# A change to a kernel

A Trainium2 kernel in raw Bass. Each change is traced through the code before it is run; then its result is given, and at the end why.

## The inputs

From the reference program:

~~~python
D_MODEL = 1024
BATCH = 1
SEQ = 256
DEPTH = 2
DEC_BATCH = 8
DEC_SEQ = 4
PAST_LEN = 1024
PAGE_SIZE = 128
N_EVEN = (DEPTH + 1) // 2
N_ODD = DEPTH // 2
HEAD_DIM = 64
N_Q_HEADS = 8
N_KV_HEADS = 2
Q_PER_KV = N_Q_HEADS // N_KV_HEADS
ROT_DIM = HEAD_DIM // 4
ROPE_THETA = 500000.0
N_IDX_HEADS = 4
IDX_DIM = 64
TOPK_MAX = 256
Q_BLOCK = 128
ATTN_DIM = N_Q_HEADS * HEAD_DIM
KV_DIM = N_KV_HEADS * HEAD_DIM
CONV_DIM = D_MODEL // 2
CONV_W = 3
IN_EVEN_SIZES = (ATTN_DIM, KV_DIM, KV_DIM, N_IDX_HEADS * IDX_DIM, IDX_DIM, N_IDX_HEADS, CONV_DIM, CONV_DIM, CONV_DIM)
IN_EVEN_DIM = sum(IN_EVEN_SIZES)
IN_EVEN_SPLITS = tuple(int(c) for c in np.cumsum(IN_EVEN_SIZES)[:-1])
OUT_EVEN_DIM = ATTN_DIM + CONV_DIM
RWKV_HEAD = 64
RWKV_HEADS = D_MODEL // RWKV_HEAD
LORA_W = 64
LORA_A = 64
LORA_G = 128
GN_EPS = 64e-5
D_FF = 2816
N_EXPERTS = 8
TOP_K_EXPERTS = 2
RMS_EPS = 1e-6
kernel_name = 'dsa_shortconv_rwkv7_moe_step'
~~~

## The kernel

This version passes the check below. Parts that the changes do not touch are left out, as marked.

~~~python
from contextlib import ExitStack
import numpy as np
import concourse.bass as bass
from concourse import mybir
F32 = mybir.dt.float32
I32 = mybir.dt.int32
U32 = mybir.dt.uint32
ALU = mybir.AluOpType
ACT = mybir.ActivationFunctionType
AX = mybir.AxisListType
P = 128
D = 1024
KC = D // P
TP = 256
NB, TS = 8, 4
NS = NB * TS
T = TP + NS
TILES = ((0, 128), (128, 128), (256, NS))
# ... lines 19 to 26 left out
NE = 8
RH = 16
POOL_ROWS = 48
CH = 64
NCH = TP // CH
CAP = 96
# ... lines 33 to 58 left out
def constants():
# ... lines 60 to 63 left out
    c["ones"] = np.ones((P, P))
# ... lines 65 to 74 left out
    cos, sin = np.ones((P, T)), np.zeros((P, T))
    for h in (0, HD):
        for half in (0, 8):
# ... lines 78 to 82 left out
    c["causal_new"] = np.where(p // NS <= p % TS, 0.0, NEG)[:, None] * np.ones((1, TS))
# ... lines 84 to 103 left out
    c["before"] = p[:, None] < p[None, :]
# ... lines 105 to 129 left out
def slots_of_weights(inputs):
# ... lines 131 to 141 left out
    for q in range(FC // 2):
        for i, (n, half) in enumerate((n, half) for n in ("ffn_gate", "ffn_up") for half in range(2)):
            tiles[f"gu{q}_{i}"] = turned(of(n)[512 * half:512 * half + 512, 256 * q:256 * q + 256])
    for half in range(2):
# ... lines 146 to 157 left out
    for i, t in enumerate(tiles.values()):
# ... lines 159 to 165 left out
def build(nc, I, O):
    LAST = NE - 1
    expert_rows = nc.dram_tensor("expert_rows", (LAST * CAP, D), F32, kind="Internal").ap()
# ... lines 169 to 183 left out
    def sem(name):
        return ctx.enter_context(nc.semaphore(name))
    ring = [sbt(f"ring{i}", [P, SLOT]) for i in range(RING)]
    cst = sbt("cst", [P, NCOL])
    C = {k: cst[:, a:b] for k, (a, b) in COL.items()}
# ... lines 189 to 193 left out
    bk = [nc.alloc_psum_tensor(f"bk{i}", [P, 512], F32) for i in range(8)]
# ... lines 195 to 296 left out
    quarter = lambda c: slice(32 * (c % 4), 32 * (c % 4) + 32)
# ... lines 298 to 304 left out
    HEADS = [P, 2, 2, KC]
    L = sbt("L", HEADS + [CH], at=starts["t1"])
    Y = sbt("Y", HEADS + [CH], at=starts["cum"])
    X = sbt("X", HEADS + [CH], at=starts["aT"])
    M = sbt("M", HEADS + [CH], at=starts["mx"])
    Cj = [sbt(f"Cj{i}", HEADS + [CH], at=starts[n]) for i, n in enumerate(("lwT", "cumx"))]
# ... lines 311 to 344 left out
    pick = sbt("pick", [P, 3, CAP])
    xe = sbt("xe", [P, KC, CAP])
    ye = sbt("ye", [CAP, D])
# ... lines 348 to 351 left out
    xr = sbt("xr", [P, 3, D])
# ... lines 353 to 364 left out
    sel = sbt("sel", [P, 3, NE])
    comb = sbt("comb", [P, 3, NE])
    gates = sbt("gates", [P, 3, 2])
    NIT = NE * (T // CAP)
    rank = sbt("rank", [P, 3, NIT + NE])
    share = sbt("share", [P, 3, NIT])
    blocks_f = sbt("blocks_f", [1, 8])
    row_ss = sbt("row_ss", [P, 3, 2])
# ... lines 373 to 375 left out
    N_BLK = T // CAP
# ... lines 377 to 382 left out
    row_no = sbt("row_no", [CAP, NE], U32)
    free_rows = sbt("free_rows", [P, NE * N_BLK])
    row_no_f = sbt("row_no_f", [CAP, NE])
    in_slot = sbt("in_slot", [P, 3, NE * CAP], at=starts["xT"])
    assert ends["in_slot"] <= starts["ms"]
    slot_no = sbt("slot_no", [P, P], at=starts["xT"])
    slot_mine = sbt("slot_mine", [CAP, NE, 32], at=starts["pick"])
    assert ends["slot_mine"] <= starts["xe"]
    assert ends["got"] <= starts["ms"]
    blocks = sbt("blocks", [1, 1], I32)
    ssf = sbt("ssf", [P, 3])
    give = sbt("give", [P, 3, CAP], at=starts["rs"])
    giveT = sbt("giveT", [CAP, T], at=starts["ms"])
    part_at = (SBUF_END - 2 * 4 * PART, SBUF_END - 4 * PART, starts["ring0"])
    assert place[0] <= part_at[0] and starts["gT"] + 4 * KC * T <= part_at[0]
    assert starts["y_rows"] + 4 * 3 * D <= SBUF_END and ends["gst2"] <= SBUF_END
    parts = [sbt(f"part{i}", [P, PART], at=part_at[i]) for i in range(3)]
    OUT_0 = 7
    OUT_1 = OUT_0 + 2
    N_OUT = OUT_1 + 1 + 3
    SCATTER = ((0, 0), (0, 1), (1, 0), (1, 1), (2, 0), (2, 1))
    MIXED = 6 * KC
    DONE_AT = (2, 4, 6)
    ident_in, x_in, cst_in, vec_in, x2_in = (
        sem(n + "_then_pieces") for n in ("ident_in", "x_in", "cst_in", "vec_in", "x2_in"))
# ... lines 408 to 413 stand in the diff
    sq_ok, ssq_mm, ms_ok, sd_ok, xn_ok = sem("sq_ok"), sem("ssq_mm"), sem("ms_ok"), sem("sd_ok"), sem("xn_ok")
    job_mm, job_ok = sem("job_mm"), sem("job_ok")
    iw_ok = sem("iw_ok")
    rot_mm, rope_ok, rope_pool = sem("rot_mm"), sem("rope_ok"), sem("rope_pool")
    qs_ok = sem("qs_ok")
    turn_mm, turn_ok = sem("turn_mm"), sem("turn_ok")
    temp_out, vnew_in = sem("temp_out"), sem("vnew_in_then_pieces7")
    ids_in = sem("ids_in")
    ik_in, k_in = ([sem(f"{n}_in{g}") for g in range(2)] for n in ("ik_then_v_then_tokens", "k_then_token"))
    kT_mm, kT_ok, qk_mm, qk_ok = sem("kT_mm"), sem("kT_ok"), sem("qk_mm"), sem("qk_ok")
    ikT_mm, ikT_ok, idx_mm, idx_ok = sem("ikT_mm"), sem("ikT_ok"), sem("idx_then_row_mm"), sem("idx_then_in_slot_ok")
    sel_ok, spread_mm, att_ok = sem("sel_then_row_ok"), sem("spread_mm"), sem("att_ok")
    exps_ok, ps_ok, psT_mm, psT_ok = sem("exps_ok"), sem("ps_ok"), sem("psT_mm"), sem("psT_ok")
    pvs_mm, pvs_ok = sem("pvs_mm"), sem("pvs_ok")
    ip_mm, ip_ok = sem("ip_mm"), sem("ip_ok")
    sp_mm, sp_ok, shift_ok, expp_ok = sem("sp_mm"), sem("sp_ok"), sem("shift_ok"), sem("expp_ok")
    pp_ok, ppT_mm, ppT_ok, pvp_mm, pvp_ok = sem("pp_ok"), sem("ppT_mm"), sem("ppT_ok"), sem("pvp_mm"), sem("pvp_ok")
    conv_ok = sem("conv_ok")
    omp_mm, omp_ok = sem("omp_mm"), sem("omp_ok")
    om_mm, om_ok = sem("om_mm"), sem("om_ok")
    gu_mm, silu_ok, hid_ok, down_mm, down_ok = sem("gu_mm"), sem("silu_ok"), sem("hid_ok"), sem("down_mm"), sem("down_ok")
    low_then_xx, scaled_mix_then_ye, lh_mm, lh_ok = (sem(n) for n in ("low_then_xx", "scaled_mix_then_ye", "lh_mm", "lh_ok"))
    el_ok, mask_ok, cum_ok, e_ok, kf_ok = (sem(n) for n in ("el_ok", "mask_ok", "cum_ok", "e_ok", "kf_ok"))
# ... lines 437 to 445 left out
    tk_mm, tk_ok, lg_mm, gx_ok, sel2_ok = (sem(n) for n in ("tk_mm", "tk_ok", "lg_mm", "gx_ok", "sel2_ok"))
    rt_in, rank_mm, blocks_ok = sem("rt_in"), sem("rank_mm"), sem("blocks_ok")
    pick_ok, xe_mm, xe_ok, gt_mm, gt_ok = (sem(n) for n in ("pick_ok", "xe_mm", "xe_ok", "gt_mm", "gt_ok"))
# ... lines 449 to 459 left out
    small_at = {n: i + 1 for i, n in enumerate(("rs", "iw", "iw_s", "isum", "quota", "heads", "out"))}
    done_at = {n: i + 1 for i, n in enumerate(("ones", "pages", "mean", "ms0", "cos", "rs2", "iq_s", "iw_s", "sum0", "sum1", "counts",
# ... lines 462 to 466 left out
    for j, (n, cols) in enumerate(IN_JOBS):
# ... lines 468 to 473 left out
    for half in range(2):
# ... lines 475 to 477 left out
    for i, n in enumerate("wag"):
        plan.add(n + "1", P, KC * LOW[i], scaled_mix_then_ye, KC * (i + 1))
    for i, n in enumerate("wag"):
        plan.add(n + "2", LOW[i], SLOT, job_mm, NIN + KC * (i + 1))
    for i, m in enumerate((1, 0, 2)):
# ... lines 483 to 487 left out
    for n, it in enumerate(plan.items):
# ... lines 489 to 506 left out
        half = int(name[-1])
# ... lines 508 to 515 left out
        def link(ins):
            count[0] += 1
            ins.then_inc(s, 1)
            eng.wait_ge(s, count[0])
        return link
    mm = nc.tensor.matmul
    def half_(i):
        return slice(HD * i, HD * i + HD)
# ... lines 524 to 546 left out
    bank_of = {n: GRP[(20 + i) % 3] for i, n in enumerate(DELTA)}
    bank_of["c2"] = bank_of["c3"] = bank_of["c1"]
    counted = lambda names: {n: i + 1 for i, n in enumerate(names)}
# ... lines 550 to 580 left out
    def rms_act(act, n, src, square):
        for c in range(KC):
            nc.scalar.activation(square[:, c], src[:, c], ACT.Square).then_inc(sq_ok, 1)
        act.wait_ge(ms_ok, n + 1)
        nc.scalar.activation(rs[:], ms[:], ACT.Sqrt).then_inc(sd_ok, 1)
    def rms_pe(pe, n, square, bank):
        pe.wait_ge(xn_ok, (n + 1) * (KC + 1))
        mm(bk[bank][:, 0:T], C["ones"], square[:, 0], start=True, stop=True).then_inc(ssq_mm, 1)
    def rms_factor(dve, link, n, bank=0):
# ... lines 590 to 601 left out
    def _(sp):
        HEAD_COLS = COL["ones"][1]
# ... lines 604 to 606 left out
        def matrix_load(n):
            name, rows_, cols_, freed_by, value = plan.items[n]
            sp.dma_start(ring[n][0:rows_, 0:cols_], I["weights"][n, 0:rows_, 0:cols_]).then_inc(slot_in[n], 16)
# ... lines 610 to 614 left out
        for n, (name, rows_, cols_, freed_by, value) in enumerate(plan.items):
# ... lines 616 to 628 left out
            sp.dma_start(slot[0:rows_, 0:cols_], I["weights"][n, 0:rows_, 0:cols_]).then_inc(slot_in[n % RING], 16)
# ... lines 630 to 671 left out
    def _(pe):
# ... lines 673 to 741 left out
        mm(bk[6][:, 0:T], C["ones"], sq0[:, 0], start=True, stop=True)
        for i, (t0, tn) in enumerate(TILES):
            last = mm(bk[7][0:tn, i:i + 1], sq0[:, 0, t0:t0 + tn], C["ones"][:, 0:1], start=True, stop=True)
# ... lines 745 to 753 left out
        for i, (t0, tn) in enumerate(TILES):
            last = nc.tensor.transpose(bk[4][0:tn, 8 * i:8 * i + NIH], iwT[:, t0:t0 + tn], C["ident"][0:NIH, 0:NIH])
# ... lines 756 to 807 left out
        for i, (t0, tn) in enumerate(TILES):
            for m, part in enumerate((rp[:, RK], raw[:, 8], rp[:, RIK])):
                last = nc.tensor.transpose(bk[1 + i][0:tn, m * P:(m + 1) * P], part[:, t0:t0 + tn], C["ident"])
# ... lines 811 to 862 left out
        def out_prompt(ks):
            if ks[0] >= 4:
                pe.wait_ge(conv_ok, ks[0] - 3)
            for c in range(KC):
                w = weights(pe, n0 + c)[:, :].rearrange("p (k n) -> p k n", k=KC)
                for k in ks:
# ... lines 869 to 956 left out
        for half in range(2):
# ... lines 958 to 970 left out
        def down_products(i, ks):
            pe.wait_ge(scaled_mix_then_ye, KC * (i + 1))
            for k in ks:
# ... lines 974 to 1050 left out
        for j in range(1, 6):
# ... lines 1052 to 1057 left out
            for p2 in range(2):
                pe.wait_ge(m_ok, 2 * (j - 1) + p2 + 1)
                pe.wait_ge(x_ok, 2 * (j - 1) + p2 + 1)
                product(4 * (j - 1) + 2 + p2, p2, X, M, 1).then_inc(lv_mm, 1)
# ... lines 1062 to 1071 left out
        def turn_s(src, rows_):
            for hp in range(KC):
                last = nc.tensor.transpose(bk[6 + hp // 4][0:rows_, (hp % 4) * P:(hp % 4 + 1) * P], src[:, hp],
# ... lines 1075 to 1095 left out
        for p2 in range(2):
# ... lines 1097 to 1106 left out
            if p2 == 0:
                turned_s(pe, "G")
                for hp in range(KC):
                    for par in range(2):
                        r = slice(HD * par, HD * par + NS)
# ... lines 1112 to 1118 left out
        def small(lhs, rhs):
            for hp in range(KC):
                for par in range(2):
                    r = slice(HD * par, HD * par + NS)
# ... lines 1123 to 1139 left out
        for i, (name, before) in enumerate((("B0", "A1"), ("B1", "W0"), ("K0", "W1"), ("K1", "B0"))):
            turned(pe, before)
# ... lines 1142 to 1167 left out
        for half in range(2):
# ... lines 1169 to 1183 left out
        for n, name in enumerate(("D01", "D23")):
# ... lines 1185 to 1249 left out
        for hp in range(KC):
            for par in range(2):
                r = slice(HD * par, HD * par + NS)
# ... lines 1253 to 1293 left out
        def turn_y(c, i):
            t0, tn = TILES[i]
            if i < 2:
                return nc.tensor.transpose(bk[yT_bank(c)][:, t0:t0 + tn], y_rows[:, i, c * P:(c + 1) * P], C["ident"])
            r = slice(NS * (c // 2), NS * (c // 2) + NS)
            return nc.tensor.transpose(bk[yT_bank(c)][:, t0:t0 + tn], y_s[r, P * (c % 2):P * (c % 2) + P], C["ident"][r, r])
# ... lines 1300 to 1318 left out
        def projected(c):
            if c == 4:
                pe.wait_ge(tk_ok, 3)
            pe.wait_ge(om_ok, KC + c + 1)
            for i, (t0, tn) in enumerate(TILES):
                last = nc.tensor.transpose(bk[i][0:tn, P * (c % 4):P * (c % 4) + P], xT[:, c, t0:t0 + tn], C["ident"])
                if c % 4 == 3:
                    last.then_inc(tk_mm, 1)
            pe.wait_ge(xn_ok, 2 * KC + 2 + c + 1)
            mm(bk[3][0:NE, 0:T], w_rt[:, c], x_g[:, c % 2], start=c == 0, stop=c == KC - 1).then_inc(lg_mm, 1)
# ... lines 1329 to 1331 left out
            pe.wait_ge(slot_in[(n0 + c) % RING], landed[n0 + c])
            w = ro[c][:, :].rearrange("p (k n) -> p k n", k=KC)
            for k in range(KC):
                if c == 0:
                    pe.wait_ge(*oT_at[k])
                last = mm(bk[OUT_BANK(c)][:, 0:T], w[:, k], gT[:, k], start=k == 0, stop=k == KC - 1)
            last.then_inc(om_mm, 1)
            if c == 1:
                pe.wait_ge(s_ok, 4)
                turned(pe, "c3")
                for hp in range(KC):
                    last = nc.tensor.transpose(bk[bank_of["c3"][hp // 4]][0:HD, (hp % 4) * P:(hp % 4 + 1) * P],
                                               Sp[:, 1, hp], C["ident"])
                last.then_inc(turn_mm, 1)
            if c == 2:
                pe.wait_ge(turn_ok, 4)
                pe.wait_ge(rt_in, 32)
                projected(0)
            if c >= 2:
                projected(c - 1)
        projected(KC - 1)
        n0 += KC
        pe.wait_ge(gn_dve, gd_at["lgT"])
        for i, (t0, tn) in enumerate(TILES):
# ... lines 1356 to 1370 stand in the diff
            for i in range(3):
                in_parts = xr[:, i].rearrange("p (k q d) -> p q k d", k=KC, q=4)
                for g in range(3):
                    for q in range(4):
                        last = mm(gate_bk[g // 2][32 * q:32 * q + 32, 256 * (g % 2):256 * (g % 2) + 256],
                                  pick[:, i, 32 * g:32 * g + 32], in_parts[:, q],
                                  start=i == 0 and g != 1, stop=i == 2, skip_group_check=True)
            last.then_inc(xe_mm, 1)
        def token_of_slot(blk):
            pe.wait_ge(in_slot_ok, blk + (IDX_OK + 1))
            for i in range(3):
                slots = in_slot[:, i].rearrange("p (e g s) -> p g e s", g=3, s=32)
                for g in range(3):
                    last = mm(down_bk[0][32 * g:32 * g + 32, 0:NE * 32], token_no[:, i], slots[:, g], start=i == 0, stop=i == 2)
            last.then_inc(row_mm, 1)
        def scatter(blk, g):
            i, half = SCATTER[g]
            if g == 0:
                pe.wait_ge(gt_ok, blk + 1)
                pe.wait_ge(ye_ok, blk * (2 * NE) + 2 * NE)
            if g == 1:
                pe.wait_ge(scaled_mix_then_ye, blk * (2 * NE) + MIXED + 2 * NE)
            if g >= 3:
                pe.wait_ge(sc_ok, blk * 6 + 6 + g - 2)
            t0, tn = TILES[i]
            for q in range(tn // 32):
                at = 32 * (q + half * (i == 2))
                last = mm(up_bk[g % 3][at:at + 32, :], giveT[:, t0 + 32 * q:t0 + 32 * q + 32],
                          ye[:, 512 * half:512 * half + 512], start=True, stop=True)
            last.then_inc(sc_mm, 1)
        def piece(blk, e, ph, i):
            landed_, base, step = piece_in(PART_OF[ph], i)
            pe.wait_ge(landed_, blk * (2 * NE * step) + (base + step * (2 * e + ph // 3 + 1)))
        def widen(blk, e, ph, banks, done, before_k):
            for k in range(KC):
                before_k(k)
                piece(blk, e, ph, k)
                for g in range(3):
                    for c in range(4):
                        last = mm(banks[g][32 * c:32 * c + 32, 0:FQ], xe[:, k, 32 * g:32 * g + 32],
                                  parts[PART_OF[ph]][:, FH * k + FQ * c:FH * k + FQ * c + FQ],
                                  start=k == 0, stop=k == KC - 1)
                    if k == KC - 1:
                        last.then_inc(done, 1)
                if k < KC - 1:
                    last.then_inc(piece_use, 1)
        def narrow(blk, e, ph, half):
            for m in range(NM):
                for i in range((D * m) // FH + (m > 0), (D * m + D - 1) // FH + 1):
                    piece(blk, e, ph, i)
                for g in range(3):
                    if m == 0:
                        pe.wait_ge(hid_ok, blk * (6 * NE) + FC + 6 * e + 3 * half + g + 1)
                    for q in range(4):
                        last = mm(down_bk[g // 2][32 * q:32 * q + 32, 256 * (g % 2):256 * (g % 2) + 256],
                                  hidT[:, half, g, 32 * m:32 * m + 32],
                                  parts[PART_OF[ph]][:, D * m + 256 * q:D * m + 256 * q + 256],
                                  start=half == 0 and m == 0 and g != 1, stop=half == 1 and m == NM - 1,
                                  skip_group_check=True)
                if m < NM - 1:
                    last.then_inc(piece_use, 1)
# ... lines 1432 to 1439 stand in the diff
                    pe.wait_ge(sc_ok, blk * 6 + 6)
            def gate1_k(k):
                if k == 0:
                    pe.wait_ge(silu_ok, blk * (6 * NE) + FC + 6 * e + 3)
            def up1_k(k):
                if k == 0:
                    pe.wait_ge(hid_ok, blk * (6 * NE) + FC + 6 * e + 3)
            widen(blk, e, 0, gate_bk, gu_mm, gate0_k)
            widen(blk, e, 1, up_bk, up_mm, up0_k)
            if e == 0:
                token_of_slot(blk)
            widen(blk, e, 2, gate_bk, gu_mm, gate1_k)
            widen(blk, e, 3, up_bk, up_mm, up1_k)
            if e:
                pe.wait_ge(ye_ok, blk * (2 * NE) + 2 * e)
                pe.wait_ge(scaled_mix_then_ye, blk * (2 * NE) + MIXED + 2 * e)
            else:
                pe.wait_ge(row_ok, blk * 3 + (SEL_OK + 1))
            narrow(blk, e, 4, 0)
            if e == LAST:
                pe.wait_ge(silu_ok, blk * (6 * NE) + FC + 6 * e + 6)
                pe.wait_ge(pick_ok, blk + 2)
                for i, (t0, tn) in enumerate(TILES):
# ... lines 1463 to 1473 stand in the diff
            for g in range(6):
                scatter(blk, g)
    @block.scalar
    def _(act):
        act.wait_ge(small_dve, done_at["ones"])
        nc.scalar.copy(rstd[:], ss[:])
        act.dma_start(pg_rep[:], I["pages"]).then_inc(ids_in, 16)
        act.dma_start(vecT[:], I["vectors"]).then_inc(vec_in, 16)
        for c in range(KC):
            act.wait_ge(xT_in[c // 4], 16)
            nc.scalar.activation(sq0[:, c], xT[:, c], ACT.Square).then_inc(ss_ok, 1)
        def in_raw(j):
            act.wait_ge(job_mm, j + 1)
            if j == 0:
                nc.scalar.copy(raw[0:HD, 0], bk[1][0:HD, 0:T])
                nc.scalar.copy(raw[HD:P, 0], bk[1][0:HD, 0:T])
                nc.scalar.copy(iwT[:], bk[1][HD:HD + NIH, 0:T]).then_inc(job_ok, 1)
            else:
                nc.scalar.copy(raw[:, j], bk[1 + j % 3][:, 0:T]).then_inc(job_ok, 1)
        def ikeys(bs):
            for b in bs:
                act.wait_ge(ikT_mm, b + 1)
                nc.scalar.copy(ikeysT[:, b], bk[(0, 5)[b % 2]][:]).then_inc(ikT_ok, 1)
# ... lines 1497 to 1500 left out
        def exps(i):
            n = P * (i + 1)
            act.wait_ge(shift_ok, i + 1)
            for h in range(NQ):
                nc.scalar.activation(probs[:, i, h, 0:n], probs[:, i, h, 0:n], ACT.Exp, bias=mxp[:, i, h:h + 1],
                                     accum_out=smp[:, i, h:h + 1]).then_inc(expp_ok, 1)
# ... lines 1507 to 1521 left out
        for i, (t0, tn) in enumerate(TILES):
# ... lines 1523 to 1530 left out
        for i, (t0, tn) in enumerate(TILES):
# ... lines 1532 to 1575 left out
        for g in range(2):
            act.wait_ge(att_ok, 2 * (g + 1))
            nc.scalar.activation(att_s[:, g], att_s[:, g], ACT.Exp, bias=mxs[:, g:g + 1],
                                 accum_out=sms[:, g:g + 1]).then_inc(exps_ok, 1)
# ... lines 1580 to 1598 left out
        for c in range(KC):
            act.wait_ge(down_ok, c + 1)
            nc.scalar.activation(sq2[:, c], xT[:, c], ACT.Square).then_inc(sq_ok, 1)
        act.wait_ge(ms_ok, 2)
        nc.scalar.activation(rs[:], ms[:], ACT.Sqrt).then_inc(sd_ok, 1)
        for i, (r, f) in enumerate(((HD, ACT.Tanh), (HD, ACT.Copy), (P, ACT.Sigmoid))):
# ... lines 1605 to 1636 left out
        nc.scalar.activation(sqk[:, 0:4], t1[:, 0:4], ACT.Square).then_inc(sqk_ok, 1)
# ... lines 1638 to 1640 left out
        nc.scalar.activation(sqk[:, 4:8], t1[:, 4:8], ACT.Square).then_inc(sqk_ok, 1)
# ... lines 1642 to 1680 left out
        for par in range(2):
            r = slice(HD * par, HD * par + NS)
# ... lines 1683 to 1688 left out
        for i, name in enumerate(("B0", "B1", "K0", "K1")):
# ... lines 1690 to 1721 left out
        for par in range(2):
            r = slice(HD * par, HD * par + NS)
# ... lines 1724 to 1729 left out
        def square(i, ready, value):
            act.wait_ge(ready, value)
            src, dst = (y_s, gsq_s) if i == 2 else (y_rows[:, i], gsq[:, i])
            nc.scalar.activation(dst, src, ACT.Square).then_inc(gn_act, 1)
# ... lines 1734 to 1739 left out
            for odd in range(2):
                last = nc.scalar.copy(Ss[:, hp, HALF_NB * odd:HALF_NB * odd + HALF_NB], bk[K_BANKS[hp][odd]][:, 0:HALF_NB])
            last.then_inc(sm_act, 1)
        square(0, gn_pool, gp_at["c0"])
        square(2, gn_dve, gd_at["c2"])
        new_state(0)
        square(1, gn_dve, gd_at["c1"])
        new_state(1)
        root(0)
        root(2)
        new_state(2)
        new_state(3)
        root(1)
        for hp in range(4, KC):
            new_state(hp)
        for j, c in enumerate(ON_POOL):
            act.wait_ge(yT_mm, c + 1)
            w_ = VEC["rwkv_ln_w"] + c
            nc.scalar.activation(z[:, j], bk[yT_bank(c)][:, 0:T], ACT.Copy, scale=vecT[:, w_:w_ + 1]).then_inc(gn_act, 1)
        act.wait_ge(turn_mm, 4)
        for i in range(2):
            last = nc.scalar.copy(st_rows[:, 8 * i:8 * i + 8].rearrange("p h k -> p (h k)"), bk[bank_of["c3"][i]][0:HD, :])
        last.then_inc(turn_ok, 1)
# ... lines 1763 to 1776 stand in the diff
        for i, (t0, tn) in enumerate(TILES):
            last = nc.scalar.activation(gates[0:tn, i, 1:2], gates[0:tn, i, 1:2], ACT.Exp)
        last.then_inc(gx_ok, 1)
        gate_bk, down_bk = bk[0:3], bk[6:8]
        def expert(blk, e):
            for half in range(2):
                for g in range(3):
                    n = 6 * e + 3 * half + g
                    act.wait_ge(gu_mm, blk * (6 * NE) + FC + n + 1)
                    if n >= 3:
                        act.wait_ge(hid_ok, blk * (6 * NE) + FC + n - 2)
                    nc.scalar.activation(sg2[:, g], gate_bk[g][:, 0:FQ], ACT.Silu).then_inc(silu_ok, 1)
            act.wait_ge(down_mm, blk * (2 * NE) + FC + 2 * e + 2)
            if e:
                act.wait_ge(rows_out, blk * (16 * LAST) + 16 * e)
            for half in range(2):
                q = 2 * half
                for g in range(3):
                    last = nc.scalar.copy(ye[32 * g:32 * g + 32, 256 * q:256 * q + 256],
                                          down_bk[g // 2][32 * q:32 * q + 32, 256 * (g % 2):256 * (g % 2) + 256])
                last.then_inc((ye_ok, scaled_mix_then_ye)[half], 1)
            if e < LAST:
                act.wait_ge(ye_ok, blk * (2 * NE) + 2 * e + 2)
                act.wait_ge(scaled_mix_then_ye, blk * (2 * NE) + MIXED + 2 * e + 2)
                act.dma_start(expert_rows[CAP * e:CAP * e + CAP, :], ye[:]).then_inc(rows_out, 16)
        act.wait_ge(blocks_ok, 1)
        n_blocks = act.value_load(blocks[0:1, 0:1], min_val=1, max_val=T // CAP)
# ... lines 1804 to 1808 left out
        for i, (t0, tn) in enumerate(TILES):
            act.wait_ge(sc_ok, n_blocks * 6 + DONE_AT[i])
            nc.scalar.activation(y_out[0:tn, i], acc[0:tn, i], ACT.Square, accum_out=ssf[0:tn, i:i + 1]).then_inc(sq_ok, 1)
# ... lines 1812 to 1816 left out
    def _(dve):
        link = chained(dve, dve_chain)
        V = nc.vector
# ... lines 1820 to 1861 left out
        def prompt_scores(i):
# ... lines 1863 to 1869 left out
            link(V.tensor_reduce(mxp[:, i], probs[:, i, :, 0:n], AX.X, ALU.max))
# ... lines 1871 to 1877 left out
        for g in range(2):
            r = slice(HD * g, HD * g + HD)
# ... lines 1880 to 1887 left out
        V.tensor_reduce(iw_s[:], iw_w[:], AX.X, ALU.add).then_inc(small_dve, 1)
# ... lines 1889 to 1941 left out
        link(V.tensor_reduce(thr[0:NS, :], turned_[0:NS, :], AX.X, ALU.min))
# ... lines 1943 to 1948 left out
        V.tensor_reduce(count[:, 0:1], left[:], AX.X, ALU.add)
        V.tensor_reduce(count[:, 1:2], equal[:], AX.X, ALU.add)
# ... lines 1951 to 1966 left out
        for g in range(2):
# ... lines 1968 to 1976 left out
            link(V.tensor_reduce(mxs[:, g:g + 1], att_s[:, g], AX.X, ALU.max))
# ... lines 1978 to 1983 left out
        gain1 = vecT[:, VEC["norm_ffn_even"]:VEC["norm_ffn_even"] + KC].unsqueeze(2)
        dve.wait_ge(omp_ok, 1)
        for c in range(KC):
            V.tensor_tensor(xn1[:, c, 0:TP], xT[:, c, 0:TP], gain1[:, c].broadcast_to([P, TP]), ALU.mult)
# ... lines 1988 to 2007 left out
        V.tensor_tensor(xn1[:, :, TP:T], xT[:, :, TP:T], gain1.broadcast_to([P, KC, NS]), ALU.mult).then_inc(xn_ok, KC)
        dve.wait_ge(sq_ok, KC)
# ... lines 2010 to 2024 left out
        for half in range(2):
# ... lines 2026 to 2034 left out
            if half == 0:
                dve.wait_ge(sq_ok, KC + 4)
                link(V.tensor_tensor(sq2[:, 0:2], sq2[:, 0:2], sq2[:, 2:4], ALU.add))
                dve.wait_ge(out_done, 16 * OUT_0)
                for i, m in enumerate((1, 4, 5)):
                    r, at, v_ = LORA_RANK[i], LORA_COL[i], VEC["mu"] + KC * m
                    w = weights(dve, index_of("wag"[i] + "1"))[:, 0:KC * r].rearrange("p (k n) -> p k n", k=KC)
                    mu = vecT[:, v_:v_ + KC].unsqueeze(2).broadcast_to([P, KC, r])
                    link(V.tensor_tensor(wS[:, :, at:at + r], w, mu, ALU.mult))
                    V.tensor_tensor(wS[:, :, at + r:at + 2 * r], wS[:, :, at:at + r], w, ALU.subtract).then_inc(scaled_mix_then_ye, KC)
        dve.wait_ge(sq_ok, 2 * KC)
# ... lines 2046 to 2049 left out
        for i, r in enumerate(LORA_RANK):
            dve.wait_ge(lh_mm, i + 1)
            a = slice(0, r)
            b, b_bank = (a, 0) if i == 2 else (slice(r, 2 * r), 5 + i)
# ... lines 2054 to 2057 left out
        V.tensor_tensor(xn2[:], xg2[:, :, 0:T], rs[:].unsqueeze(1).broadcast_to([P, KC, T]), ALU.mult).then_inc(low_then_xx, 1)
# ... lines 2059 to 2073 left out
        for c in range(4):
            r = quarter(c)
            V.tensor_copy(head_of[r].rearrange("p h a v -> p (h a) v"),
                          C["ident"][r, 32 * c + 12:32 * c + 16].unsqueeze(2).broadcast_to([32, 4, HD]))
# ... lines 2078 to 2113 left out
        def turned_pass(p2):
            V.transpose(X[:, p2, 0].rearrange("p h t -> p (h t)"), Y[:, p2, 0].rearrange("p h t -> p (h t)"))
            for a in range(2):
                last = V.transpose(X[half_(1 - a), p2, 1].rearrange("p h t -> p (h t)"),
                                   Y[half_(a), p2, 1].rearrange("p h t -> p (h t)"))
            last.then_inc(x_ok, 1)
        per_head = lambda x, n=KC: x.unsqueeze(1).broadcast_to([P, n, x.shape[1]])
# ... lines 2121 to 2162 left out
        for par in range(2):
            V.tensor_tensor(Ys[half_(par)], banked(6 + par)[half_(par), :, 0:NS],
                            C["level0T"][half_(par), 0:NS].unsqueeze(1).broadcast_to([HD, KC, NS]), ALU.mult)
            last = V.tensor_tensor(Gs[half_(par)], banked(6 + par)[half_(par)],
                                   C["sample_mask"][half_(par)].unsqueeze(1).broadcast_to([HD, KC, 2 * NS]), ALU.mult)
# ... lines 2168 to 2171 left out
        for p2 in range(2):
# ... lines 2173 to 2179 left out
            if p2 == 0:
                dve.wait_ge(sm_mm, sm_at["L"])
                for par in range(2):
                    r = slice(HD * par, HD * par + NS)
                    last = V.tensor_tensor(Cs[r], bk[6 + par][r, 0:KC * NS].rearrange("p (h t) -> p h t", h=KC),
                                           C["levels"][r, CH:CH + NS].unsqueeze(1).broadcast_to([NS, KC, NS]), ALU.mult)
# ... lines 2186 to 2190 left out
        for par in range(2):
            r = slice(HD * par, HD * par + NS)
            last = V.tensor_tensor(Ys[r], bk[6 + par][r, 0:KC * NS].rearrange("p (h t) -> p h t", h=KC), Ys[r], ALU.add)
        last.then_inc(sm_dve, 1)
        for i, name in enumerate(("B0", "B1", "K0", "K1")):
# ... lines 2196 to 2210 left out
        def carried(i, c, half):
            h = slice(4 * half, 4 * half + 4)
            V.tensor_tensor(FT[:, c - 1, h, 0:CH], banked4(i)[:, :, 0:CH], per_head(C["ident64"], 4), ALU.add)
            return V.tensor_tensor(FT[:, c - 1, h, CH:P], banked4(i)[:, :, CH:P], AR[:, h, TP + CH * c:TP + CH * c + CH], ALU.add)
        for half in range(2):
# ... lines 2216 to 2221 left out
        decay = lambda c: PC[:, :, c:c + 1].broadcast_to([P, KC, HD])
# ... lines 2223 to 2245 left out
        per_value = lambda x: x.unsqueeze(2).broadcast_to([P, x.shape[1], HD])
# ... lines 2247 to 2251 left out
        def mean(i):
            link(V.tensor_reduce(gn_of(gst, i), gn_rows[i], AX.X, ALU.add))
# ... lines 2254 to 2257 left out
        def variance(i):
            dve.wait_ge(gn_act, ga_at[f"q{i}"])
            link(V.tensor_reduce(gn_of(gst2, i), gn_sq[i], AX.X, ALU.add))
# ... lines 2261 to 2268 left out
        for par in range(2):
            r = slice(HD * par, HD * par + NS)
# ... lines 2271 to 2278 left out
        for par in range(2):
            r = slice(HD * par + NS, HD * par + 2 * NS)
# ... lines 2281 to 2308 left out
        V.memset(xr[:, 2], 0.0)
        V.memset(lg[:], 0.0)
        V.memset(rank[:], -1.0)
        V.memset(share[:], 0.0)
        V.memset(row_ss[:], 1.0).then_inc(gn_dve, 1)
        dve.wait_ge(gn_dve, gd_at["cleared"])
        for c in range(KC):
            dve.wait_ge(om_mm, KC + c + 1)
            V.tensor_tensor(xT[:, c], xT[:, c], bk[OUT_BANK(c)][:, 0:T], ALU.add).then_inc(om_ok, 1)
            dve.wait_ge(om_ok, KC + c + 1)
            if c >= 2:
                dve.wait_ge(lg_mm, c - 1)
            g_ = VEC["norm_ffn_odd"] + c
            V.tensor_scalar(x_g[:, c % 2], xT[:, c], vecT[:, g_:g_ + 1], None, ALU.mult).then_inc(xn_ok, 1)
        dve.wait_ge(lg_mm, KC)
        V.tensor_copy(lgT[:], bk[3][0:NE, 0:T]).then_inc(gn_dve, 1)
        dve.wait_ge(lg_mm, KC + 1)
        V.tensor_copy(lg[:, 0:2].rearrange("p i e -> p (i e)"), bk[3][:, T:T + 2 * NE])
        link(V.tensor_copy(lg[0:NS, 2], bk[3][0:NS, T + 2 * NE:T + 3 * NE]))
        for i in range(3):
            last = V.max(top_v[:, i], lg[:, i])
        link(last)
        for i in range(3):
            last = V.max_index(top_i[:, i], top_v[:, i], lg[:, i])
        link(last)
        link(V.tensor_copy(top_f[:], top_i[:]))
        slots3 = C["slots"][:, 0:NE].unsqueeze(1).broadcast_to([P, 3, NE])
# ... lines 2336 to 2342 stand in the diff
        dve.wait_ge(sd_ok, 3)
        link(V.reciprocal(ssf[:], ssf[:]))
        V.tensor_tensor(gates[:, :, 1], gates[:, :, 1], ssf[:], ALU.mult).then_inc(gx_ok, 1)
        up_bk, down_bk = bk[3:6], bk[6:8]
        up_bk, down_bk = bk[3:6], bk[6:8]
        def picks():
            for i in range(3):
                last = V.tensor_scalar(pick[:, i], C["slots"][:, 1:CAP + 1], rank[:, i, 0:1], ssf[:, i:i + 1],
# ... lines 2351 to 2364 stand in the diff
            for q in range(4):
                for g in range(3):
                    row = xr[32 * g:32 * g + 32, j].rearrange("p (k q d) -> p q k d", k=KC, q=4)
# ... lines 2368 to 2374 stand in the diff
                mine = rank[:, i, bass.ds(blk * NE + 1, NE)].unsqueeze(2).broadcast_to([P, NE, CAP])
                last = V.tensor_tensor(in_slot[:, i].rearrange("p (e s) -> p e s", e=NE), numbers, mine, ALU.is_equal)
            last.then_inc(in_slot_ok, 1)
        def rows_of_slots(blk):
            dve.wait_ge(row_mm, blk + (IDX_MM + 1))
            for g in range(3):
                r = slice(32 * g, 32 * g + 32)
                last = V.tensor_tensor(slot_mine[r], bk[6][r, 0:NE * 32].rearrange("p (e s) -> p e s", e=NE),
                                       C["ident"][r, r].unsqueeze(1).broadcast_to([32, NE, 32]), ALU.mult)
            last.then_inc(row_ok, 1)
            dve.wait_ge(row_ok, blk * 3 + (SEL_OK + 1))
            V.tensor_reduce(row_no_f[:], slot_mine[:], AX.X, ALU.add).then_inc(row_ok, 1)
            dve.wait_ge(row_ok, blk * 3 + (SEL_OK + 2))
            V.tensor_copy(row_no[:], row_no_f[:]).then_inc(row_ok, 1)
        def gives(blk, e):
            for i, (t0, tn) in enumerate(TILES):
                r = slice(0, tn)
                last = V.tensor_scalar(give[r, i], C["slots"][r, 1:CAP + 1], rank[r, i, bass.ds(blk * NE + e, 1)],
                                       share[r, i, bass.ds(blk * NE + e, 1)], ALU.is_equal, ALU.mult)
            return last
        def rows_in(blk, first, last_):
            for n in range(first, last_):
                i, j = n // 2, n % 2
                tn = TILES[i][1]
# ... lines 2399 to 2403 left out
        def add_rows(blk):
            dve.wait_ge(spot_then_rows, blk * 7 + 7)
            for g in range(6):
                i, half = SCATTER[g]
                tn = TILES[i][1]
# ... lines 2409 to 2420 left out
                dve.wait_ge(hp_ok, blk * (6 * NE) + n + 1)
                V.transpose(hidT[:, half, g], hp[:, g]).then_inc(hid_ok, 1)
        def expert(blk, e):
            if e == LAST:
                rows_in(blk, 0, 4)
            hidden(blk, e, 0)
            if e == 0:
                rows_of_slots(blk)
            if e == LAST:
                gives(blk, e).then_inc(pick_ok, 1)
                rows_in(blk, 4, 6)
            hidden(blk, e, 1)
            rows_turned(blk, e)
            if e == LAST:
                dve.wait_ge(gt_mm, blk + 1)
                V.tensor_copy(giveT[:], bk[2][0:CAP, 0:T]).then_inc(gt_ok, 1)
            if e:
                dve.wait_ge(rows_out, blk * (16 * LAST) + 16 * e)
            dve.wait_ge(down_mm, blk * (2 * NE) + FC + 2 * e + 2)
            for half in range(2):
                q = 2 * half + 1
                for g in range(3):
                    last = V.tensor_copy(ye[32 * g:32 * g + 32, 256 * q:256 * q + 256],
# ... lines 2444 to 2458 stand in the diff
            V.tensor_scalar(token_no[:, i], C["ones"][:, 0:32], row_ss[:, 0, 0:1], float(P * i), ALU.mult, ALU.add)
        for b in range(1, T // CAP):
            V.tensor_scalar(rank[:, 0:2, NE * b:NE * b + NE], rank[:, 0:2, 0:NE], -float(CAP * b), None, ALU.add)
            last = V.tensor_scalar(rank[0:NS, 2, NE * b:NE * b + NE], rank[0:NS, 2, 0:NE], -float(CAP * b), None, ALU.add)
        V.tensor_tensor(comb[:], hot1[:], rank[:, :, 0:NE], ALU.mult)
        link(V.tensor_tensor(lg[:], hot2[:], rank[:, :, 0:NE], ALU.mult))
        V.tensor_reduce(pos[:, :, 0], comb[:], AX.X, ALU.add)
        V.tensor_scalar(kept[:], top_f[:, :, 0:2], LAST - 0.5, None, ALU.is_lt)
        link(V.tensor_reduce(pos[:, :, 1], lg[:], AX.X, ALU.add))
        link(V.scalar_tensor_tensor(first_row[:], top_f[:, :, 0:2], float(CAP), pos[:], ALU.mult, ALU.add))
        by_block = lambda x, b: x[:, 6 * b:6 * b + 6].rearrange("p (i j) -> p i j", i=3)
        for b in range(N_BLK):
            last = V.scalar_tensor_tensor(by_block(weight, b), pos[:], float(CAP * b), kept[:], ALU.is_gt, ALU.mult)
        link(last)
        for b in range(N_BLK):
            last = V.scalar_tensor_tensor(by_block(weight, b), pos[:], float(CAP * b + CAP), by_block(weight, b),
                                          ALU.is_le, ALU.mult)
        link(last)
        for b in range(N_BLK):
            last = V.scalar_tensor_tensor(by_block(spot, b), first_row[:], -float(CAP * b + 1), by_block(weight, b),
                                          ALU.add, ALU.mult)
        link(last)
        dve.wait_ge(gx_ok, 2)
        link(V.tensor_scalar(gates[:, :, 0], gates[:, :, 1], 1.0, None, ALU.add))
# ... lines 2483 to 2486 left out
        V.tensor_tensor(hot1[:], hot1[:], gates[:, :, 0:1].broadcast_to([P, 3, NE]), ALU.mult)
        link(V.tensor_tensor(hot2[:], hot2[:], gates[:, :, 1:2].broadcast_to([P, 3, NE]), ALU.mult))
        link(V.tensor_tensor(comb[:], hot1[:], hot2[:], ALU.add))
        for b in range(T // CAP):
# ... lines 2491 to 2494 left out
        V.tensor_copy(blocks_f[0:1, 3:4], blocks_f[0:1, 1:2]).then_inc(sc_ok, 6)
        dve.wait_ge(blocks_ok, 1)
        n_blocks = dve.value_load(blocks[0:1, 0:1], min_val=1, max_val=T // CAP)
# ... lines 2498 to 2505 left out
        for i, (t0, tn) in enumerate(TILES):
            of_tile = ssf[0:tn, i:i + 1]
            dve.wait_ge(sq_ok, 2 * KC + 7 + i)
# ... lines 2509 to 2514 left out
    def _(pool):
        link = chained(pool, pool_chain)
# ... lines 2517 to 2543 left out
        for g in range(2):
            r = slice(HD * g, HD * g + HD)
# ... lines 2546 to 2608 left out
        for j in range(1, 6):
            if j == 2:
                pool.wait_ge(rr_ok, 1)
            for p2 in range(2):
                if j >= 3:
                    pool.wait_ge(lv_mm, 4 * (j - 3) + p2 + 1)
                G_.tensor_tensor(Cj[j % 2][:, p2].rearrange("p a h t -> p (a h) t"), L[:, p2].rearrange("p a h t -> p (a h) t"),
                                 C["levels"][:, j * CH:(j + 1) * CH].unsqueeze(1).broadcast_to([P, 2 * KC, CH]),
# ... lines 2617 to 2621 left out
        for a in range(2):
            new = news(BK, a).rearrange("p c (b t) -> p c b t", b=NB)
            last = G_.tensor_tensor(new, new, PS[:].unsqueeze(3).broadcast_to([P, KC, NB, TS]), ALU.mult)
        last.then_inc(sm_pool, 1)
        pool.wait_ge(sm_act, sa_at["B"])
        for hp in range(KC):
            G_.tensor_tensor(BKm[:, hp], BKs[:, hp].unsqueeze(1).broadcast_to([P, NB, HD]),
                             C["sample_row"].unsqueeze(2).broadcast_to([P, NB, HD]), ALU.mult).then_inc(sm_pool, 1)
        pool.wait_ge(sm_mm, sm_at["E"])
        for hp in range(KC):
            old = Ss[:, hp].rearrange("p (b v) -> p b v", b=NB)
            G_.tensor_tensor(old, old, PS[:, hp].unsqueeze(2).broadcast_to([P, NB, HD]), ALU.mult).then_inc(sm_pool, 1)
# ... lines 2634 to 2640 left out
        G_.tensor_tensor(y_0, y_0, gst[:, 0].unsqueeze(2).broadcast_to([P, RH, HD]), ALU.subtract).then_inc(gn_pool, 1)
        pool.wait_ge(gn_dve, gd_at["r0"])
        pool.wait_ge(gn_pool, gp_at["c0"])
        G_.tensor_tensor(y_0, y_0, gst2[:, 0].unsqueeze(2).broadcast_to([P, RH, HD]), ALU.mult).then_inc(gn_pool, 1)
        for j, c in enumerate(ON_POOL):
# ... lines 2646 to 2648 left out
        for half in range(2):
            pool.wait_ge(tk_ok, 3 * half + 3)
            cols = slice(512 * half, 512 * half + 512)
            G_.tensor_copy(acc[:, 0:2, cols], xr[:, 0:2, cols])
            G_.tensor_copy(acc[0:NS, 2, cols], xr[0:NS, 2, cols]).then_inc(gn_pool, 1)
        pool.wait_ge(blocks_ok, 1)
        n_blocks = pool.value_load(blocks[0:1, 0:1], min_val=1, max_val=T // CAP)
        pool.wait_ge(xe_mm, 1)
        pool.wait_ge(gn_pool, gp_at["acc1"])
        for i, (t0, tn) in enumerate(TILES):
            last = G_.tensor_scalar(xr[0:tn, i], xr[0:tn, i], ssf[0:tn, i:i + 1], None, ALU.mult)
        last.then_inc(gn_pool, 1)
        pool.wait_ge(gn_pool, gp_at["normed"])
        pool.dma_start(token_rows[0:TP].rearrange("(i p) d -> p i d", p=P), xr[:, 0:2]).then_inc(tokens_out, 16)
        pool.dma_start(token_rows[TP:T], xr[0:NS, 2]).then_inc(tokens_out, 16)
        pool.wait_ge(tokens_out, IK_IN + 32)
        with pool.Fori(0, n_blocks) as blk:
            pool.wait_ge(row_ok, blk * 3 + (SEL_OK + 3))
            for e in range(NE):
                if e >= 2:
                    pool.wait_ge(xe_ok, blk * (2 * NE) + 2 * e - 1)
                if e != 1:
                    nc.gpsimd.tensor_tensor(free_rows[:, bass.ds(blk * NE + e, 1)], row_ss[:, 0, 0:1], row_ss[:, 0, 0:1], ALU.add)
                pool.indirect_dma_start(xr[0:CAP, e % 2], None, token_rows,
# ... lines 2673 to 2675 left out
            for n in range(6):
                tn = TILES[n // 2][1]
                if n >= 2:
                    pool.wait_ge(spot_then_rows, blk * 7 + n)
                if n != 1:
                    nc.gpsimd.tensor_tensor(free_now[:, bass.ds(blk * 6 + n, 1)], row_ss[:, 0, 0:1], row_ss[:, 0, 0:1], ALU.add)
# ... lines 2682 to 2718 left out
    arrays, I, O = {}, {}, {}
    for name, a in laid_out(inputs).items():
        arrays[f"in_{name}"] = a
        I[name] = nc.dram_tensor(f"in_{name}", a.shape, mybir.dt.from_np(a.dtype), kind="ExternalInput").ap()
# ... lines 2723 to 2729 left out
~~~

## The check

Each version is built for the chip and then run in the instruction-level simulator with its race detector on. The run must end, and the outputs must be finite and agree with the reference within bounds. A version can fail by a data race, a semaphore race, a deadlock, NaN or inf, wrong values, a read of memory that it has not written, or a refusal by the build. The simulator fills memory that was never written with NaN and refuses most reads of bytes that still belong to an earlier tile.

## Change 1, to the kernel above

~~~diff
--- before.py
+++ after.py
@@ -408,6 +408,7 @@
     slot_in = [sem(f"slot_in{i}") for i in range(RING)]
     out_done = sem("out_done")
     dve_chain, pool_chain = sem("dve_chain"), sem("pool_chain")
+    xe_low = sem("xe_low")
     xT_in = (x_in, x2_in)
     xg_ok, ss_ok, sq0_ok = sem("xg_ok"), sem("ss_ok"), sem("sq0_ok")
     small_mm, small_dve = sem("small_mm"), sem("small_dve")
@@ -1356,15 +1357,14 @@
             last = nc.tensor.transpose(bk[3][0:tn, T + NE * i:T + NE * i + NE], lgT[:, t0:t0 + tn], C["ident"][0:NE, 0:NE])
         last.then_inc(lg_mm, 1)
         pe.wait_ge(sel2_ok, 1)
-        pe.wait_ge(tk_ok, 6)
         for i, (t0, tn) in enumerate(TILES):
             for j in range(i + 1):
                 jn = TILES[j][1]
-                last = mm(bk[0][0:tn, NE * i:NE * i + NE], C["before" if j == i else "ones"][0:jn, 0:tn], sel[0:jn, j],
+                last = mm(bk[4][0:tn, NE * i:NE * i + NE], C["before" if j == i else "ones"][0:jn, 0:tn], sel[0:jn, j],
                           start=j == 0, stop=j == i)
         for j in range(3):
             jn = TILES[j][1]
-            last = mm(bk[0][0:1, 4 * NE:5 * NE], C["ones"][0:jn, 0:1], sel[0:jn, j], start=j == 0, stop=j == 2)
+            last = mm(bk[4][0:1, 4 * NE:5 * NE], C["ones"][0:jn, 0:1], sel[0:jn, j], start=j == 0, stop=j == 2)
         last.then_inc(rank_mm, 1)
         gate_bk, up_bk, down_bk = bk[0:3], bk[3:6], bk[6:8]
         def gather():
@@ -1432,8 +1432,10 @@
             last.then_inc(down_mm, 1)
         def expert(blk, e):
             def gate0_k(k):
+                if k == KC // 2:
+                    pe.wait_ge(xe_ok, blk * (2 * NE) + 2 * e + 2)
                 if k == 0:
-                    pe.wait_ge(xe_ok, blk * (2 * NE) + 2 * e + 2)
+                    pe.wait_ge(xe_low, blk * NE + e + 1)
                     pe.wait_ge(silu_ok, blk * (6 * NE) + FC + 6 * e)
             def up0_k(k):
                 if k == 0 and e == 0:
@@ -1463,11 +1465,12 @@
                     last = nc.tensor.transpose(gate_bk[2][0:CAP, t0:t0 + tn], give[0:tn, i], C["ident"][0:tn, 0:tn])
                 last.then_inc(gt_mm, 1)
             narrow(blk, e, 5, 1)
+        pe.wait_ge(lg_mm, KC + 1)
+        pe.wait_ge(tk_ok, 6)
+        pe.wait_ge(pick_ok, 1)
+        gather()
         pe.wait_ge(blocks_ok, 1)
         n_blocks = pe.value_load(blocks[0:1, 0:1], min_val=1, max_val=T // CAP)
-        pe.wait_ge(lg_mm, KC + 1)
-        pe.wait_ge(pick_ok, 1)
-        gather()
         with pe.Fori(0, n_blocks) as blk:
             for e in range(NE):
                 expert(blk, e)
@@ -1763,14 +1766,19 @@
         act.wait_ge(turn_ok, 4)
         act.dma_start(O["wkv_prompt"][0, 0].rearrange("h v k -> v h k"), st_rows[:]).then_inc(out_done, 16)
         act.wait_ge(gn_dve, gd_at["cleared"])
-        for half in range(2):
-            for i, (t0, tn) in enumerate(TILES):
-                act.wait_ge(tk_mm, 3 * half + i + 1)
-                x_half = xr[0:tn, i, 512 * half:512 * half + 512]
-                nc.scalar.copy(x_half, bk[i][0:tn, :]).then_inc(sq_ok, 1)
-                act.wait_ge(sq_ok, 2 * KC + 3 * half + i + 1)
-                nc.scalar.activation(bk[i][0:tn, :], x_half, ACT.Square,
-                                     accum_out=row_ss[0:tn, i, half:half + 1]).then_inc(tk_ok, 1)
+        for i, (t0, tn) in enumerate(TILES):
+            act.wait_ge(tk_mm, i + 1)
+            x_half = xr[0:tn, i, 0:512]
+            nc.scalar.copy(x_half, bk[i][0:tn, :]).then_inc(sq_ok, 1)
+            act.wait_ge(sq_ok, 2 * KC + i + 1)
+            nc.scalar.activation(bk[i][0:tn, :], x_half, ACT.Square, accum_out=row_ss[0:tn, i, 0:1]).then_inc(tk_ok, 1)
+        for i, (t0, tn) in enumerate(TILES):
+            act.wait_ge(tk_mm, 3 + i + 1)
+            nc.scalar.activation(xr[0:tn, i, 512:1024], bk[i][0:tn, :], ACT.Square,
+                                 accum_out=row_ss[0:tn, i, 1:2]).then_inc(sq_ok, 1)
+        for i, (t0, tn) in enumerate(TILES):
+            act.wait_ge(sq_ok, 2 * KC + 3 + i + 1)
+            nc.scalar.copy(xr[0:tn, i, 512:1024], bk[i][0:tn, :]).then_inc(tk_ok, 1)
         act.wait_ge(gn_dve, gd_at["ssq"])
         nc.scalar.activation(ssf[:], ssf[:], ACT.Sqrt).then_inc(sd_ok, 1)
         act.wait_ge(gx_ok, 1)
@@ -2336,7 +2344,7 @@
         V.tensor_tensor(hot1[:], slots3, top_f[:, :, 0:1].broadcast_to([P, 3, NE]), ALU.is_equal)
         link(V.tensor_tensor(hot2[:], slots3, top_f[:, :, 1:2].broadcast_to([P, 3, NE]), ALU.is_equal))
         V.tensor_tensor(sel[:], hot1[:], hot2[:], ALU.add).then_inc(sel2_ok, 1)
-        dve.wait_ge(tk_ok, 6)
+        dve.wait_ge(sq_ok, 2 * KC + 6)
         link(V.tensor_tensor(ssf[:], row_ss[:, :, 0], row_ss[:, :, 1], ALU.add))
         V.tensor_scalar(ssf[:], ssf[:], 1.0 / D, EPS, ALU.mult, ALU.add).then_inc(gn_dve, 1)
         V.tensor_tensor(gates[:, :, 1], top_v[:, :, 1], top_v[:, :, 0], ALU.subtract)
@@ -2351,14 +2359,17 @@
                                        ALU.is_equal, ALU.mult)
             return last
         row_gain = vecT[:, VEC["norm_ffn_odd"]:VEC["norm_ffn_odd"] + KC]
+        K_HALVES = (slice(0, KC // 2), slice(KC // 2, KC))
+        def gained_k(ks):
+            return V.tensor_tensor(xe[:, ks], xe[:, ks], row_gain[:, ks].unsqueeze(2).broadcast_to([P, KC // 2, CAP]), ALU.mult)
         def columns_in():
             dve.wait_ge(xe_mm, 1)
-            for g in range(3):
-                last = V.transpose(xe[:, :, 32 * g:32 * g + 32],
-                                   bk[g // 2][:, 256 * (g % 2):256 * (g % 2) + 256].rearrange("p (k s) -> p k s", k=KC))
-            last.then_inc(xe_ok, 1)
-            dve.wait_ge(xe_ok, 1)
-            V.tensor_tensor(xe[:], xe[:], row_gain.unsqueeze(2).broadcast_to([P, KC, CAP]), ALU.mult).then_inc(xe_ok, 1)
+            for ks in K_HALVES:
+                for g in range(3):
+                    rows_ = bk[g // 2][:, 256 * (g % 2):256 * (g % 2) + 256].rearrange("p (k s) -> p k s", k=KC)
+                    last = V.transpose(xe[:, ks, 32 * g:32 * g + 32], rows_[:, ks])
+                link(last)
+                gained_k(ks).then_inc(*((xe_low, 1), (xe_ok, 2))[ks.start > 0])
         def rows_turned(blk, e):
             j = e % 2
             dve.wait_ge(token_in[j], blk * (16 * (NE // 2)) + (K_IN + 16 * (e // 2 + 1)))
@@ -2368,7 +2379,8 @@
                     last = V.transpose(xe[32 * q:32 * q + 32, :, 32 * g:32 * g + 32], row[:, q])
             last.then_inc(xe_ok, 1)
             dve.wait_ge(xe_ok, blk * (2 * NE) + 2 * e + 3)
-            V.tensor_tensor(xe[:], xe[:], row_gain.unsqueeze(2).broadcast_to([P, KC, CAP]), ALU.mult).then_inc(xe_ok, 1)
+            gained_k(K_HALVES[0]).then_inc(xe_low, 1)
+            gained_k(K_HALVES[1]).then_inc(xe_ok, 1)
         def slots_of(blk):
             numbers = C["slots"][:, 1:CAP + 1].unsqueeze(1).broadcast_to([P, NE, CAP])
             for i in range(3):
@@ -2444,15 +2456,15 @@
                                          down_bk[g // 2][32 * q:32 * q + 32, 256 * (g % 2):256 * (g % 2) + 256])
                 last.then_inc((ye_ok, scaled_mix_then_ye)[half], 1)
         dve.wait_ge(rank_mm, 1)
-        V.scalar_tensor_tensor(rank[:, 0:2, 0:NE], bk[0][:, 0:2 * NE].rearrange("p (i e) -> p i e", i=2), 1.0, sel[:, 0:2],
+        V.scalar_tensor_tensor(rank[:, 0:2, 0:NE], bk[4][:, 0:2 * NE].rearrange("p (i e) -> p i e", i=2), 1.0, sel[:, 0:2],
                                ALU.add, ALU.mult)
-        V.scalar_tensor_tensor(rank[0:NS, 2, 0:NE], bk[0][0:NS, 2 * NE:3 * NE], 1.0, sel[0:NS, 2], ALU.add, ALU.mult)
-        link(V.tensor_reduce(blocks_f[0:1, 0:1], bk[0][0:1, 4 * NE:5 * NE], AX.X, ALU.max))
+        link(V.scalar_tensor_tensor(rank[0:NS, 2, 0:NE], bk[4][0:NS, 2 * NE:3 * NE], 1.0, sel[0:NS, 2], ALU.add, ALU.mult))
+        picks().then_inc(pick_ok, 1)
+        link(V.tensor_reduce(blocks_f[0:1, 0:1], bk[4][0:1, 4 * NE:5 * NE], AX.X, ALU.max))
         for b in range(1, T // CAP):
             last = V.tensor_scalar(blocks_f[0:1, b:b + 1], blocks_f[0:1, 0:1], float(CAP * b), None, ALU.is_gt)
         link(last)
         V.scalar_tensor_tensor(blocks[:], blocks_f[0:1, 1:2], 1.0, blocks_f[0:1, 2:3], ALU.add, ALU.add).then_inc(blocks_ok, 1)
-        picks().then_inc(pick_ok, 1)
         link(V.tensor_tensor(slot_no[:], C["ident"], C["slots"], ALU.mult))
         link(V.tensor_reduce(row_ss[:, 0, 0:1], slot_no[:], AX.X, ALU.add))
         for i in range(3):
~~~

### Trace

**Step 1. The hunks in order.**
- 408: new semaphore `xe_low`.
- 1356: the PE wait `tk_ok` 6 goes from before the rank products. Their output moves from `bk[0]` to `bk[4]`, columns 0:24 and 32:40.
- 1432: `gate0_k` waits `xe_low` at k=0 and `xe_ok` at k=4.
- 1463: `gather()` moves before the `blocks_ok` wait and value load, behind `lg_mm`, `tk_ok` 6 and `pick_ok` 1.
- 1763: ACT's second half squares into `xr[..., 512:1024]` (sq_ok), then copies `bk[i]` there (tk_ok).
- 2336: DVE waits `sq_ok` 2*KC+6 instead of `tk_ok` 6.
- 2351: `K_HALVES`, `gained_k`, and `columns_in` in two halves.
- 2368: the gain in `rows_turned` is split between `xe_low` and `xe_ok`.
- 2444: DVE reads `bk[4]`; `picks()` comes before the block count.

**Step 2. Is `bk[4]` free when PE writes the ranks?** Logits use `bk[3]`, projections `bk[0:3]`, and the output products `bk[OUT_BANK(c)]`, whose definition is left out. If `OUT_BANK` includes 4, DVE reads it in `V.tensor_tensor(xT[:, c], xT[:, c], bk[OUT_BANK(c)]...)`. All eight adds precede `V.tensor_tensor(sel[:], ...).then_inc(sel2_ok, 1)` in DVE's FIFO, and PE still waits `sel2_ok` 1. ACT's earlier reads (`yT_bank`, the `c3` turns) precede its first `tk_ok` increments, and PE waited `tk_ok` 3 at c=4. After that, ACT touches only `bk[0:3]`. The sel wait and `tk_ok` 3 together leave no earlier reader.

**Step 3. What overwrites `bk[4]` after the ranks?** `gather` writes `gate_bk[0]` and `gate_bk[1]`, banks 0 and 1. Next is `up_bk` = `bk[3:6]` in `widen(blk, 0, 1, ...)`, where `up0_k` at k=0, e=0 has `pe.wait_ge(sc_ok, blk * 6 + 6)`. DVE supplies six in `V.tensor_copy(blocks_f[0:1, 3:4], ...).then_inc(sc_ok, 6)`, after all three reads of `bk[4]`. DVE's reads wait `rank_mm` 1, so PE and DVE never share the bank.

**Step 4. Accumulation flags in `bk[4]`.** Group i has products j=0..i, `start=j == 0`. Trips are i=0 (columns 0:8, one product), i=1 (8:16, two), i=2 (16:24, three), then the count at 32:40 with three. Each group ends before the next start clears the bank's bits. The Trainium skill's page on PSUM says a start clears bits and not data, so the finished sums stay.

**Step 5. ACT's new second half.** Is `sq_ok` counted right? After two norms it is 2*KC = 16. First-half copies give 17, 18, 19, and their squares give `tk_ok` 1, 2, 3. Second-half squares wait `tk_mm` 4, 5, 6 and give `sq_ok` 20, 21, 22. Copies wait `sq_ok` 20, 21, 22 and give `tk_ok` 4, 5, 6. The square's junk in `xr[0:tn, i, 512:1024]` is overwritten only after its own increment, so the write pair is ordered. The square no longer writes `bk[i]`, so the copy finds the projection intact. The final norm still waits `2 * KC + 7 + i`, i.e. 23, 24, 25. Both functions take a PSUM input and an SBUF output, legal for ACT.

**Step 6. Does DVE at `sq_ok` 22 see all of `row_ss`?** Column 0 was accumulated by squares that signal `tk_ok`, not `sq_ok`. They precede the second-half squares on ACT's strict FIFO queue, and ACT attaches an increment to the last of several instructions elsewhere too (`in_raw`). The 22nd increment comes from the last square, column 1 of tile 2. DVE's later overwrite `row_ss[:, 0, 0:1]` follows that wait as well.

**Step 7. Who relied on DVE having seen `tk_ok` 6?** The ACT copies may now still run while DVE works. Pool's `acc` copies wait `tk_ok` 3 and 6 themselves. Pool's scaling of `xr` waits `xe_mm` 1, which PE raises after `tk_ok` 6. DVE's `columns_in` waits `xe_mm` before touching banks 0 and 1. The `slot_no` write over `xT` follows `rank_mm`, hence every PE transpose of `xT`. The SP queue's waits for pieces are left out and cannot be checked.

**Step 8. `gather` in its new place.** It reads `pick`, which needs `rank[:, i, 0:1]` and `ssf`. The rank write for tile 2 is now in a `link`, so both writes are complete before `picks()`. `ssf` passed `link(V.reciprocal(ssf[:], ssf[:]))` earlier in DVE order. The rows of `xr` need `tk_ok` 6, and those of tile 2 beyond 32 are the memset, finished before `cleared`. The banks it overwrites were last read by ACT's copies, also under `tk_ok` 6. The rows for b >= 1 write columns from 8 up, leaving column 0 alone.

**Step 9. Can this order lock up?** `pick_ok` 1 needs `rank_mm` (sent before PE's wait), and `sd_ok` 3, which needs ACT's Sqrt after `gd_at["ssq"]`, which needs `sq_ok` 22. ACT's copies before the Sqrt need only `tk_mm` 6, sent in `projected(7)`. `blocks_ok` comes later from DVE without needing `xe_mm`. No wait in the circle points back at `gather`.

**Step 10. `columns_in`.** Half 0: three transposes [128, 4, 32] into `xe[:, 0:4]`, `link(last)`, the gain over [128, 4, 96], `xe_low` = 1. Half 1: `xe[:, 4:8]`, link, gain, `xe_ok` = 2. The index `ks.start > 0` is 0, then 1. The second transposes touch other columns than those PE may be reading. `row_gain[:, ks]` is [P, 4], matching `KC // 2`. `link` counts at build time and would be wrong inside `Fori`. The call line is left out, but `wait_ge(xe_mm, 1)` and the absence of a `blk` argument fit a call outside.

**Step 11. Counts in the loop.** PE at blk 0, e=0: `xe_low` 1, `xe_ok` 2. `rows_turned(0, 0)`: transposes take `xe_ok` to 3, the gains give `xe_low` 2 and `xe_ok` 4; expert 1 asks for 2 and 4. After e=3: `xe_low` 5, `xe_ok` 10; expert 4 asks for 5 and 10. After e=7: 9 and 18; blk 1, e=0 asks for 8+1 = 9 and 16+2 = 18. Pool asks `2e - 1`, at e=2 the value 3, still the transposes' increment. Only DVE increments either semaphore.

**Step 12. Does PE read a high chunk early?** `widen` calls `before_k(k)` before each chunk's products, so k=4 waits `xe_ok` before `xe[:, 4, ...]`. `widen` 1 to 3 follow on the same queue. The next transposes into `xe` come after `hidden(blk, e, 1)`, whose waits are partly left out and untouched.

**Step 13. One more semaphore.** The chip has 256 per core. Names such as `scaled_mix_then_ye` show reuse, yet the printed declarations come well short of that, and the hidden ones cannot be counted. This stays a residual risk of a build refusal.

**Step 14. Weighing.** No fault was found in counts, banks, orders or shapes. The riskiest new access is the rank output in `bk[4]` without `tk_ok` 6, closed by `pe.wait_ge(sel2_ok, 1)` before it and `pe.wait_ge(sc_ok, blk * 6 + 6)` after it. Next is `row_ss` column 0 read under `sq_ok`, closed by ACT's FIFO. The version is expected to pass; if not, the semaphore total or an unseen wait would be the place.

Verdict before the run: it passes the check (chance of passing: 85 in 100).

### Result

The version failed with a data race.

~~~text
PsumBankConflict: PSUM bank conflict (core 0): PE WRITE(bk0) and the earlier DVE READ(bk0) both use PSUM bank 0, partitions 0-31, and nothing orders them: the earlier instruction is DVE instruction #723 and engine PE is only synchronized with DVE instructions through #721.
Prior Instruction I-14684 : DVE StreamTranspose out=[dt.float32@xe_203_set+416:[[768, 128], [96, 4], [1, 32]]] in=[dt.float32@bk0_set+384:[[512, 128], [1, 128]]] 
Current Instruction I-6387 :  PE Matmult wait:S[slot_in0]>=R[PE_tmp_6384] out=[dt.float32@bk0_set:[[512, 32], [1, 352]]] in=[dt.float32@part2_246_set:[[11264, 128], [1, 352]], dt.float32@xe_203_set:[[768, 128], [1, 32]]] start_tensor_calc=True stop_tensor_calc=False tile_size=(128, 32) tile_position=(0, 0) 
~~~

## Trying a fix

PE's matmul into `bk0`, columns 0 to 351, is not ordered after DVE #723, a `StreamTranspose` reading `bk0` from element 384. That is 256 + 4 * 32: g = 1, k from 4, so `columns_in`'s second half; its output offset 416 = 4 * 96 + 32 agrees. Change 1's loop raises `xe_low` with the first half's gain, evidently #721, before that half's transposes start. Of DVE's semaphores, `gate0_k` at k = 0 waits only for `xe_low` 1, then `widen` overwrites `gate_bk`, the banks `gather` filled. Step 10 weighed columns of `xe` and missed the banks. `xe_low` must also follow every read of banks 0 and 1. Transposing everything first and splitting only the gain supplies this; a PE wait for `xe_ok` would undo the split. `rows_turned` reads `xr` and already has this order.

~~~diff
--- before.py
+++ after.py
@@ -2365,10 +2365,10 @@
         def columns_in():
             dve.wait_ge(xe_mm, 1)
-            for ks in K_HALVES:
-                for g in range(3):
-                    rows_ = bk[g // 2][:, 256 * (g % 2):256 * (g % 2) + 256].rearrange("p (k s) -> p k s", k=KC)
-                    last = V.transpose(xe[:, ks, 32 * g:32 * g + 32], rows_[:, ks])
-                link(last)
-                gained_k(ks).then_inc(*((xe_low, 1), (xe_ok, 2))[ks.start > 0])
+            for g in range(3):
+                last = V.transpose(xe[:, :, 32 * g:32 * g + 32],
+                                   bk[g // 2][:, 256 * (g % 2):256 * (g % 2) + 256].rearrange("p (k s) -> p k s", k=KC))
+            link(last)
+            gained_k(K_HALVES[0]).then_inc(xe_low, 1)
+            gained_k(K_HALVES[1]).then_inc(xe_ok, 2)
         def rows_turned(blk, e):
             j = e % 2
~~~

All three transposes now complete under `link` before the gain that raises `xe_low`, so PE's first write to a gate bank follows every DVE read of banks 0 and 1. The second gain touches only `xe[:, 4:8]`, which PE reads after `xe_ok` 2. The counts stay 1 and 2, and one `link` fewer is taken at build time. What remains is a later fault that this stop hid, in the loop or behind left-out waits. Chance of passing: 88 in 100.

The patched version passed the check.

The pass confirms that the race is cured: `xe_low` now follows all reads of banks 0 and 1 (not run on a chip). Given up is the overlap of expert 0's second-half transposes with PE; the split gain stays. "a PE wait for `xe_ok` would undo the split" is too broad: `pe.wait_ge(xe_ok, 2)` between `gather()` and the loop would undo it for the first block's expert 0 alone. "before that half's transposes start" means the second half's. "PE's first write to a gate bank" means the first write of `widen`: `gather` itself writes banks 0 and 1 before the transposes, and of the three gate banks it fills only those two. That `columns_in` is called once, before the loop, rests on lines left out.

## Why change 1 failed

The Trainium skill's PSUM page gives the rule: accesses of two engines to one bank and quadrant must be ordered, whatever their columns. Before the change `xe_ok` 2 at k=0 did that. A run on a chip could go wrong too: that page reports `PSUM_COLLISION` and wrong data for a TensorE write against a VectorE read, and the k=0 products could overwrite rows not yet transposed.

The trace in hindsight. Step 10 went wrong. It said "The second transposes touch other columns than those PE may be reading", which checks only the destination `xe` and never follows the source operand `bk[g // 2]`. Step 12 repeated this: it asked whether PE reads a high chunk early, not what the k=0 products write. Step 14's "No fault was found in counts, banks, orders or shapes" falls with them. Step 2's "After that, ACT touches only `bk[0:3]`" is too wide as well, though it played no part in the failure: in the loop ACT copies out of `down_bk`, banks 6 and 7.

The facts were already on the page. Step 3 put `gather` in banks 0 and 1, and `gate_bk, up_bk, down_bk = bk[0:3], bk[3:6], bk[6:8]` makes the first `widen` write the same banks. The old wait at k=0 had two duties, `xe` filled and those banks free. Moving it to k=4 left the second duty to `xe_low`, which did not carry it until the patched version. The ranks in `bk[4]`, named as the riskiest access, were not what the run reported.

To carry over. When one wait is split so that a consumer can start on the first half of a buffer, list everything the old wait protected, including the PSUM banks the producer still reads for its second half and the consumer's first product writes.
